# A change to a kernel

A Trainium2 kernel in raw Bass. Each change is traced through the code before it is run; then its result is given, and at the end why.

## The inputs

From the reference program:

~~~python
D_MODEL = 1024
BATCH = 1
SEQ = 512
DEPTH = 2
DEC_BATCH = 8
DEC_SEQ = 8
PAST_LEN = 4096
PAGE_SIZE = 128
HEAD_DIM = 64
RET_WIDTH = D_MODEL // 4
NSA_WIDTH = D_MODEL // 2
GDN_WIDTH = D_MODEL - RET_WIDTH - NSA_WIDTH
MIX_WIDTH = RET_WIDTH + NSA_WIDTH + GDN_WIDTH
RET_HEADS = RET_WIDTH // HEAD_DIM
NSA_HEADS = NSA_WIDTH // HEAD_DIM
NSA_KV_HEADS = 2
NSA_GROUP = NSA_HEADS // NSA_KV_HEADS
GDN_HEADS = GDN_WIDTH // HEAD_DIM
CMP_BLOCK = 32
CMP_STRIDE = 16
SEL_BLOCK = 64
N_SELECT = 16
WINDOW = 512
RET_CHUNK = 64
GDN_CHUNK = 64
CONV_WIDTH = 4
SEL_QBLK = 32
WIN_QBLK = 128
ROPE_THETA = 10000.0
EPS = 1e-6
N_CACHE_SLOTS = 4
PROJ_WIDTH = sum(w for _, w in PROJ_SPLITS)
kernel_name = 'hymba_retention_nsa_gdn_step'
_drawn_inputs = setup_inputs
def setup_inputs(seed: int = 0) -> dict:
    key = jax.random.key(seed)
    ks = jax.random.split(key, 24)
    n_pages = PAST_LEN // PAGE_SIZE
    n_used = DEC_BATCH * n_pages
    n_phys = (5 * n_used + 3) // 4
    win_buf = min(WINDOW, PAST_LEN)
    nrm = lambda k, shape, s: jax.random.normal(k, shape, jnp.float32) * s
    dt = jnp.exp(jax.random.uniform(ks[16], (DEPTH, GDN_HEADS), jnp.float32, math.log(1e-3), math.log(1e-1)))
    return {
        'x_prompt': nrm(ks[0], (BATCH, SEQ, D_MODEL), 1.0),
        'x_sample': nrm(ks[1], (DEC_BATCH, DEC_SEQ, D_MODEL), 1.0),
        'cache_nsa_kv': nrm(ks[2], (DEPTH, n_phys, PAGE_SIZE, N_CACHE_SLOTS, NSA_KV_HEADS, HEAD_DIM), 1.0),
        'page_table': jax.random.permutation(ks[3], n_phys)[:n_used].reshape(DEC_BATCH, n_pages).astype(jnp.int32),
        'state_nsa_win': nrm(ks[4], (DEPTH, DEC_BATCH, win_buf, 2, NSA_KV_HEADS, HEAD_DIM), 1.0),
        'state_ret': nrm(ks[5], (DEPTH, DEC_BATCH, RET_HEADS, HEAD_DIM, HEAD_DIM), 0.5),
        'state_gdn': nrm(ks[6], (DEPTH, DEC_BATCH, GDN_HEADS, HEAD_DIM, HEAD_DIM), 0.1),
        'state_gdn_conv': nrm(ks[7], (DEPTH, DEC_BATCH, CONV_WIDTH - 1, 3 * GDN_WIDTH), 1.0),
        'w_in': nrm(ks[8], (DEPTH, D_MODEL, PROJ_WIDTH), D_MODEL ** -0.5),
        'w_out': nrm(ks[9], (DEPTH, MIX_WIDTH, D_MODEL), MIX_WIDTH ** -0.5),
        'norm_pre': 1.0 + nrm(ks[10], (DEPTH, D_MODEL), 0.02),
        'norm_post': 1.0 + nrm(ks[11], (DEPTH, D_MODEL), 0.02),
        'ret_gn': 1.0 + nrm(ks[12], (DEPTH, RET_WIDTH), 0.02),
        'gdn_norm': 1.0 + nrm(ks[13], (DEPTH, HEAD_DIM), 0.02),
        'gdn_conv': nrm(ks[14], (DEPTH, CONV_WIDTH, 3 * GDN_WIDTH), CONV_WIDTH ** -0.5),
        'gdn_a_log': jnp.log(jax.random.uniform(ks[15], (DEPTH, GDN_HEADS), jnp.float32, 1.0, 16.0)),
        'gdn_dt_bias': dt + jnp.log(-jnp.expm1(-dt)),
        'cmp_w1': nrm(ks[17], (DEPTH, 2, CMP_BLOCK, HEAD_DIM, HEAD_DIM), (CMP_BLOCK * HEAD_DIM) ** -0.5),
        'cmp_b1': nrm(ks[18], (DEPTH, 2, HEAD_DIM), 0.02),
        'cmp_w2': nrm(ks[19], (DEPTH, 2, HEAD_DIM, HEAD_DIM), HEAD_DIM ** -0.5),
    }
def setup_inputs(seed=0):
    import zlib
    import numpy as np
    out = dict(_drawn_inputs(seed))
    spreads = {}
    factors = {'ret_gn': 12.797, 'gdn_norm': 13.052, 'cmp_b1': 37.23, 'cache_nsa_kv': 5.13}
    for name, (base, spread) in spreads.items():
        noise = np.random.default_rng([zlib.crc32(name.encode()), seed]).standard_normal(out[name].shape)
        drawn = base * np.exp(spread * noise) if base else spread * noise
        out[name] = __import__('jax').numpy.asarray(drawn.astype(out[name].dtype))
    for name, factor in factors.items():
        out[name] = (out[name] * factor).astype(out[name].dtype)
    return out
~~~

## The kernel

This version passes the check below. Parts that the changes do not touch are left out, as marked.

~~~python
import concourse.bass as bass
from concourse import mybir
from contextlib import ExitStack, contextmanager
import numpy as np
F32 = mybir.dt.float32
BF16 = mybir.dt.bfloat16
I32 = mybir.dt.int32
ALU = mybir.AluOpType
ACT = mybir.ActivationFunctionType
AX = mybir.AxisListType
D = 1024
SEQ = 512
DEPTH = 2
NB, NT = 8, 8
# ... lines 15 to 17 left out
NH, G, R = 8, 2, 4
WIN = 512
P = 128
KD = D // P
NTILE = 5
ROWS = [P, P, P, P, NB * NT]
# ... lines 24 to 40 left out
COLS = NH * NT
NKEYG = 2 * GT + 1
def constants():
# ... lines 44 to 50 left out
    pos = np.zeros((P, NTILE), np.float32)
# ... lines 52 to 106 left out
    be = np.zeros((P, GT, P))
# ... lines 108 to 122 left out
class Steps:
    def __init__(self, sem, names):
        self.sem, self.names, self.at = sem, list(names), {n: i + 1 for i, n in enumerate(names)}
        assert len(self.at) == len(self.names)
        self.next = 0
    def done(self, eng, name, ins):
        assert self.next < len(self.names) and self.names[self.next] == name, (name, self.names[self.next:self.next + 2])
        self.next += 1
        return ins.then_inc(self.sem, 1)
    def link(self, eng, name, ins):
        self.done(eng, name, ins)
        eng.wait_ge(self.sem, self.next)
    def wait(self, eng, name):
        eng.wait_ge(self.sem, self.at[name])
def b_(ap, axis, shape):
    return ap.unsqueeze(axis).broadcast_to(shape)
def build(nc, A, O):
    es = ExitStack()
    used = []
    def sb(scope, name, shape, dt=F32):
        used.append(name)
        name = name if used.count(name) == 1 else f"{name}_{used.count(name)}"
        return scope.enter_context(nc.sbuf_tensor(name, shape, dt))
    @contextmanager
    def stage(sems):
        with ExitStack() as st:
            got = [st.enter_context(nc.semaphore(n)) for n in sems]
            with nc.Block() as block:
                yield block, got
            for s in got:
                nc.gpsimd.sem_clear(s)
            nc.all_engine_barrier()
# ... lines 155 to 158 left out
    with es:
        X = sb(es, "X", [P, NTILE, D])
        MIX = sb(es, "MIX", [P, NTILE, D])
# ... lines 162 to 184 left out
        def bk(i, a=None):
            ap = bank[i][:, :]
            return ap if a is None else ap.rearrange("p (a b) -> p a b", a=a)
        with stage(["loaded", "filled"]) as (block, (loaded, filled)):
# ... lines 189 to 201 left out
        with nc.Fori(0, DEPTH) as l:
            v = dict(X=X, MIX=MIX, US=US, QRS=QRS, ones=ones, eps=eps, cf=cf, cb=cb, ident=ident, bk=bk, nc=nc, W1=W1, W2=W2, B1=B1,
                     early_columns=en, REGS=REGS)
            layer(nc, A, O, l, sb, stage, v)
        with stage(["written"]) as (block, (written,)):
# ... lines 207 to 211 left out
def layer(nc, A, O, l, sb, stage, v):
    with ExitStack() as scope:
# ... lines 214 to 216 left out
        with ExitStack() as s2:
            Y = [u[:, GQKV:GQKV + CW] for u in U]
            g_log = sb(s2, "g_log", [P, NTILE, H4])
            with ExitStack() as s3:
                project(nc, A, O, l, s3, sb, stage, v, U, Y, g_log)
            with ExitStack() as s3:
                retention(nc, A, O, l, s3, sb, stage, v, U)
            with ExitStack() as s3:
                delta(nc, A, O, l, s3, sb, stage, v, U, Y, g_log)
        with ExitStack() as s2:
            prompt_attention(nc, A, O, l, s2, sb, stage, v, U)
    with ExitStack() as scope:
        sample_attention(nc, A, O, l, scope, sb, stage, v)
    with ExitStack() as scope:
        out_project(nc, A, l, scope, sb, stage, v)
def project(nc, A, O, l, scope, sb, stage, v, U, Y, g_log):
    X, ident, bk, MIX = v['X'], v['ident'], v['bk'], v['MIX']
# ... lines 234 to 236 left out
    NC, RING = len(chunks), 4
    hT = sb(scope, "hT", [P, KD, 4 * P + 64])
    W = sb(scope, "W", [P, RING, 2, 512])
    ss = sb(scope, "ss", [P, NTILE])
# ... lines 241 to 245 left out
    sp_ = sb(scope, "sp_", [P, 3, NTILE, H4])
    nrm = sb(scope, "nrm", [P, NTILE, 8])
# ... lines 248 to 252 left out
    XP, XC = A['conv_p'], A['conv_s']
    every = range(NTILE)
    conv = lambda t: [f"{x}{t}" for x in ("c0", "c1", "c1a", "c2", "c2a", "c3", "c3a")]
    rope_n = lambda r, t: [f"{r}{x}{t}" for x in "ab12"]
    with stage(["gain", "act_s", "dve_s", "pe_s", "w_used", "proj_done", "e_act", "e_dve", "par", "raw", "shift", "rot", "outs"] +
               [f"w{i}" for i in range(RING)]) as \
            (block, (gain, act_s, dve_s, pe_s, w_used, proj_done, e_act, e_dve, par, raw, shift, rot, outs, *wsem)):
        act = Steps(act_s, [f"{n}{t}" for t in every for n in ("sq", "rt")] + ["al"] + [f"gg{t}" for t in every] + [f"bt{t}" for t in every] +
                    ["ab", "ex", "ln"] + [f"ys{t}" for t in every] + [f"gt{t}" for t in every] + [f"ng{t}" for t in every] + ["sq"] +
                    [f"rg{t}" for t in every])
        dve = Steps(dve_s, ["zero", "z1", "z2"] + [f"{n}{t}" for t in every for n in ("rs", "xn", "h0", "h1")] + ["al"] + [f"a1{t}" for t in every] +
                    ["mx"] + conv(0) + ["sg", "gl"] + sum([conv(t) for t in range(1, 5)], []) + sum([rope_n("kv", t) for t in every], []) +
                    [f"{n}{t}" for t in every for n in ("s2", "ss")] + ["rc", "q8"] + [f"nm{t}" for t in every] +
                    sum([rope_n("nq", t) + [f"nqc{t}"] for t in every], []) + sum([rope_n("rq", t) for t in every], []))
        pe = Steps(pe_s, [f"T{t}" for t in every])
        wv = A['w_in'][l].rearrange("(k p) c -> p k c", p=P)
        def have(e, c, t):
            u = c * NTILE + t
            e.wait_ge(e_dve if u % 2 else e_act, u // 2 + 1)
        def copies(e, c, engine):
            for t in every:
                u = c * NTILE + t
                if u % 2 == engine:
# ... lines 276 to 279 left out
                    else:
                        half = (b - a) // 2
                        o, i = U[t][:, a:a + half], bk(u % 8)[0:64, 0:half]
                        nc.vector.tensor_copy(o, i) if engine else nc.scalar.activation(o, i, ACT.Copy)
# ... lines 284 to 286 left out
                    else:
                        nc.scalar.activation(o, i, ACT.Copy).then_inc(e_act, 1)
        @block.sync
        def _(e):
            def weights(c, j):
                a, b = chunks[c]
                if c == 1 or c and j == RING - 1:
                    e.wait_ge(proj_done, c * NTILE)
                elif c:
                    e.wait_ge(w_used, (c - 2) * (RING - 1) + j + 1)
                e.dma_start(W[:, j, :, 0:b - a], wv[:, 2 * j:2 * j + 2, a:b]).then_inc(wsem[j], 16)
            def shifted(t):
                if t:
                    dve.wait(e, f"c3a{t-1}")
                for k in range(1, 4):
                    src = XP[3 - k + t * P:3 - k + (t + 1) * P, :] if t < 4 else XC[:, 3 - k:3 - k + NT, :]
                    e.dma_start(XS[0:ROWS[t], k - 1, :], src).then_inc(shift, 16)
# ... lines 304 to 313 left out
            e.dma_start(gpre[:, :], A['norm_pre'][l].rearrange("(k p) -> p k", p=P), allow_slow_non_contiguous=True).then_inc(gain, 16)
# ... lines 315 to 356 left out
            e.wait_ge(outs, 16 * (3 + 2 * NTILE))
            e.wait_ge(rot, 64)
        @block.scalar
        def _(e):
            for t in every:
                n = ROWS[t]
                x = xn[0:n, t % 2, :]
                if t >= 2:
                    pe.wait(e, f"T{t-2}")
                act.link(e, f"sq{t}", nc.scalar.activation(x, X[0:n, t, :], ACT.Square, accum_out=ss[0:n, t:t + 1]))
                act.link(e, f"rt{t}", nc.scalar.activation(ss[0:n, t:t + 1], ss[0:n, t:t + 1], ACT.Sqrt, scale=1.0 / D, bias=v['eps'][0:n, :]))
# ... lines 368 to 394 left out
            act.done(e, "sq", nc.scalar.activation(nrm[:, :, :], nrm[:, :, :], ACT.Sqrt, bias=v['eps'][:, :]))
# ... lines 396 to 399 left out
        def _(e):
# ... lines 401 to 403 left out
            e.wait_ge(gain, 16)
            for t in every:
                n = ROWS[t]
                act.wait(e, f"rt{t}")
                dve.link(e, f"rs{t}", nc.vector.reciprocal(ss[0:n, t:t + 1], ss[0:n, t:t + 1]))
                dve.done(e, f"xn{t}", nc.vector.tensor_scalar(xn[0:n, t % 2, :], X[0:n, t, :], ss[0:n, t:t + 1], None, ALU.mult))
                pe.wait(e, f"T{t}")
# ... lines 411 to 415 left out
            def rope(nm, t, src, dst, s, w):
                n, m = ROWS[t], w // 32
# ... lines 418 to 420 left out
                sv = src.rearrange("p s (m c) -> p s m c", c=32)
# ... lines 422 to 426 left out
            def convolve(t):
                n, y = ROWS[t], Y[t]
                e.wait_ge(shift, 48 * (t + 1))
                dve.link(e, f"c0{t}", nc.vector.tensor_tensor(y, y, cw[0:n, 3, :], ALU.mult))
# ... lines 431 to 435 left out
            for t in every:
                n = ROWS[t]
# ... lines 438 to 444 left out
            dve.done(e, "gl", nc.vector.tensor_tensor(g_log[:, :, :], sp_[:, 2, :, :], b_(alog[:, :], 1, [P, NTILE, H4]), ALU.mult))
# ... lines 446 to 458 left out
            for t in every:
                n = ROWS[t]
# ... lines 461 to 463 left out
                dve.link(e, f"ss{t}", nc.vector.tensor_reduce(nrm[0:n, t, :], tq, AX.X, ALU.add))
            act.wait(e, "sq")
            dve.link(e, "rc", nc.vector.reciprocal(nrm[:, :, :], nrm[:, :, :]))
            dve.link(e, "q8", nc.vector.tensor_scalar(nrm[:, :, 0:4], nrm[:, :, 0:4], SCALE, None, ALU.mult))
            for t in every:
                n, qk = ROWS[t], heads(Y[t][:, 0:512])
                dve.done(e, f"nm{t}", nc.vector.tensor_tensor(qk, qk, b_(nrm[0:n, t, :], 2, [n, 8, HD]), ALU.mult))
            copies(e, 6, 1)
            for t in every:
                n = ROWS[t]
# ... lines 474 to 487 left out
        def _(e):
            def transpose_rows(t):
                n = ROWS[t]
# ... lines 491 to 495 left out
                pe.done(e, f"T{t}", mm)
            def product(c, t, k):
                a, b = chunks[c]
                if t < 4:
                    return nc.tensor.matmul(bk((c * NTILE + t) % 8)[:, 0:b - a], hT[:, k, t * P:(t + 1) * P],
                                            W[:, k // 2, k % 2, 0:b - a], start=(k == 0), stop=(k == KD - 1))
                half = (b - a) // 2
                for side in range(2):
                    mm = nc.tensor.matmul(bk((c * NTILE + t) % 8)[side * 64:(side + 1) * 64, 0:half], hT[:, k, 4 * P:4 * P + 64],
                                          W[:, k // 2, k % 2, side * half:(side + 1) * half], start=(k == 0), stop=(k == KD - 1))
                return mm
            transpose_rows(0)
            for t in every:
                if t + 1 < NTILE:
# ... lines 510 to 517 left out
            for c in range(1, NC):
                for j in range(RING):
                    e.wait_ge(wsem[j], 16 * (c + 1))
                    for t in every:
                        u = c * NTILE + t
# ... lines 523 to 530 left out
def load_states(e, S, src, loaded, l):
    for h in range(H4):
        hp, o = h // 2, (h % 2) * HD
        e.dma_start(S[o:o + HD, :, hp, o:o + HD], src[l].rearrange("b h d e -> h d b e")[h]).then_inc(loaded, 16)
def retention(nc, A, O, l, scope, sb, stage, v, U):
    TILES = (0, 1, 4, 2, 3)
    ORDER = [("front", 0), ("front", 1)]
    for i in range(NTILE):
        ORDER += [("back", i)] + ([("front", i + 2)] if i + 2 < NTILE else []) + [("norm", i)]
# ... lines 540 to 551 left out
    bk, cf, ident, MIX = v['bk'], v['cf'], v['ident'], v['MIX']
    dn = ["z1", "z2"]
    pn = []
    for what, i, t in ORDER:
        if what == "front":
            dn += [f"{x}{t}" for x in ("qk", "att0", "att1", "kd")]
            dn += ["qm0", "qm1", "vm"] if t == 4 else []
            pn += [f"T{t}", f"a{t}"]
# ... lines 560 to 563 left out
        if what == "norm":
            dn += [f"{x}{t}" for x in ("m", "m2", "ce", "sq", "va", "rc", "n1", "n2", "n3")]
            dn += [f"ss{k}{j}" for k in range(4) for j in "ms"] if t == 4 else []
    with stage(["dve_s", "act_s", "pe_s", "loaded", "gl", "outs"]) as (block, (dve_s, act_s, pe_s, loaded, gl, outs)):
        dve = Steps(dve_s, dn)
        act = Steps(act_s, [f"sq{t}" for t in TILES])
        pe = Steps(pe_s, pn)
# ... lines 571 to 585 left out
        def _(e):
            for t in TILES:
                dve.wait(e, f"va{t}")
                act.done(e, f"sq{t}", nc.scalar.activation(st[0:ROWS[t], 2, :], st[0:ROWS[t], 2, :], ACT.Sqrt,
                                                           scale=1.0 / HD, bias=v['eps'][0:ROWS[t], :]))
        @block.tensor
        def _(e):
            for what, i, t in ORDER:
                u, n = U[t], ROWS[t]
                QK, ATT, KDc = QK_[:, i % 2], ATT_[:, i % 2], KDc_[:, i % 2]
                if what == "front":
# ... lines 597 to 600 left out
                    pe.done(e, f"T{t}", mm)
# ... lines 602 to 641 left out
        def _(e):
# ... lines 643 to 647 left out
            for what, i, t in ORDER:
                u, n, k = U[t], ROWS[t], int(t == 4)
                QK, ATT, KDc = QK_[:, i % 2], ATT_[:, i % 2], KDc_[:, i % 2]
                if what == "front":
                    pe.wait(e, f"T{t}")
# ... lines 653 to 682 left out
                dve.link(e, f"sq{t}", nc.vector.tensor_tensor(T1[0:n, 0:256], Ot[0:n, :], Ot[0:n, :], ALU.mult))
                dve.link(e, f"va{t}", nc.vector.tensor_reduce(st[0:n, 2, :], h3(T1[0:n, 0:256]), AX.X, ALU.add))
                act.wait(e, f"sq{t}")
# ... lines 686 to 689 left out
                if t == 4:
                    for k in range(4):
                        hp, q = divmod(k, 2)
                        t3 = T1[:, :].rearrange("p (a b) -> p a b", a=4)
                        dve.link(e, f"ss{k}m", nc.vector.tensor_tensor(t3, bk(4 + k, 4), b_(pair, 1, [P, 4, P]), ALU.mult))
                        sv = SS[:, 4 * q:4 * q + 4, hp, :]
                        dve.link(e, f"ss{k}s", nc.vector.scalar_tensor_tensor(sv, sv, cf('sdec', 2)[:, 1, hp:hp + 1], t3, ALU.mult, ALU.add))
def delta(nc, A, O, l, scope, sb, stage, v, U, Y, g_log):
# ... lines 698 to 719 left out
    gs_ = sb(scope, "gs", [P, NTILE, 7, H4])
    SL_ = sb(scope, "SL", [P, NTILE, H4, NB])
# ... lines 722 to 729 left out
    bk, cf, ident, MIX = v['bk'], v['cf'], v['ident'], v['MIX']
    heads = lambda t, i: U[t][:, i * 512:(i + 1) * 512].rearrange("p (h c) -> p h c", c=P)
    TT_, ATT_, NTt_ = ([heads(t, i) for t in range(NTILE)] for i in range(3))
    dn, pn, an = ["z1", "z2", "z3"], [], []
    ends = {}
    for what, x in ORDER:
# ... lines 736 to 748 left out
        if what == "ready0":
            dn += [f"{n}{t}" for n in ("kb", "vb", "gb", "g0", "g1", "g3", "gd", "lt", "tr", "tr2")]
            pn += [f"{n}{t}" for n in ("g", "gr", "T")]
# ... lines 752 to 765 left out
        if what == "state3":
            dn += [f"{n}{t}" for n in ("sq", "va", "rc", "n1", "n2", "n3")]
            if t == 4:
                pn += [f"su{t}"]
                dn += [f"ss{i}{j}" for i in range(4) for j in "nms"]
            an += [f"rt{t}"]
        ends[what, t] = dn[-1]
    with stage(["dve_s", "act_s", "pe_s", "loaded", "gl", "outs"]) as (block, (dve_s, act_s, pe_s, loaded, gl, outs)):
        dve, act, pe = Steps(dve_s, dn), Steps(act_s, an), Steps(pe_s, pn)
# ... lines 775 to 799 left out
        def _(e):
            for what, x in ORDER:
                if what == "level":
                    tiles, s, levels = x
                    for t in tiles if s else ():
                        n = ROWS[t]
                        pe.wait(e, f"a{t}.{s}")
                        act.done(e, f"m{t}.{s}", nc.scalar.activation(M1_[t % 2][0:n, :, 0:n], bk(4 + 2 * (t % 2), 4)[0:n, :, 0:n], ACT.Copy))
                    continue
                t = x
                n, gs = ROWS[t], gs_[:, t]
                if what == "ready0":
# ... lines 812 to 815 left out
                    src = bk(1, 4)[:, :, P - 1:P] if t < 4 else bk(1, 4)[:, :, NT - 1:64:NT]
                    act.done(e, f"sl{t}", nc.scalar.activation(SL_[:, t, :, 0:1] if t < 4 else SL_[:, t, :, :], src, ACT.Exp))
# ... lines 818 to 820 left out
                if what == "state3":
                    dve.wait(e, f"va{t}")
                    act.done(e, f"rt{t}", nc.scalar.activation(st[0:n, 2, :], st[0:n, 2, :], ACT.Sqrt, scale=1.0 / HD, bias=v['eps'][0:n, :]))
        @block.tensor
        def _(e):
            before = "z2"
            for what, x in ORDER:
                if what == "level":
                    tiles, s, levels = x
                    for t in tiles:
                        n, lane = ROWS[t], t % 2
# ... lines 832 to 836 left out
                    for t in tiles if s else ():
                        n, lane = ROWS[t], t % 2
# ... lines 839 to 849 left out
                n, k, y = ROWS[t], int(t == 4), Y[t]
# ... lines 851 to 854 left out
                if what == "ready0":
# ... lines 856 to 861 left out
                    for i in range(6):
                        src = y[:, i * P:(i + 1) * P] if i < 4 else kb[0:n, (i - 4) * P:(i - 3) * P]
                        mm = nc.tensor.transpose(bk(2 + i // 4, 4)[:, i % 4, 0:n], src, ident[0:n, 0:n])
                    pe.done(e, f"T{t}", mm)
# ... lines 866 to 912 left out
        def _(e):
# ... lines 914 to 919 left out
            def level_mask(name, t, s):
                n = ROWS[t]
                dve.link(e, name, nc.vector.tensor_tensor(NTs_[t % 2][0:n, :, 0:n], NTt_[t][0:n, :, 0:n],
                                                           b_(cf('level', P)[0:n, s, 0:n], 1, [n, H4, n]), ALU.mult))
            for what, x in ORDER:
                if what == "level":
# ... lines 926 to 933 left out
                    for t in tiles:
                        n, lane = ROWS[t], t % 2
                        T, TT = T_[lane], TT_[t]
                        eye = b_(ident[0:n, 0:n], 1, [n, H4, n])
                        if s < levels - 1:
                            pe.wait(e, f"b{t}.{s}" if s else f"a{t}.{s}")
                            dve.link(e, f"t{t}.{s}", nc.vector.tensor_tensor(T[0:n, :, 0:n], T[0:n, :, 0:n] if s else eye,
# ... lines 941 to 949 left out
                u, n, k, y = U[t], ROWS[t], int(t == 4), Y[t]
                QKT, vb, kd, NTt, ATT, gs = QKT_[:, t % SETS], vb_[:, t % SETS], kd_[:, t % SETS], NTt_[t], ATT_[t], gs_[:, t]
                hb = lambda ap: b_(ap, 2, [n, H4, HD])
                if what == "ready0":
# ... lines 954 to 964 left out
                    pe.wait(e, f"T{t}")
# ... lines 966 to 1004 left out
                if what == "state3":
                    dve.link(e, f"sq{t}", nc.vector.tensor_tensor(T1[0:n, 0:256], Ot[0:n, :], Ot[0:n, :], ALU.mult))
                    dve.link(e, f"va{t}", nc.vector.tensor_reduce(st[0:n, 2, :], h3(T1[0:n, 0:256]), AX.X, ALU.add))
                    act.wait(e, f"rt{t}")
# ... lines 1009 to 1012 left out
                    if t == 4:
                        pe.wait(e, f"su{t}")
                        for i in range(4):
# ... lines 1016 to 1018 left out
                            dve.link(e, f"ss{i}n", nc.vector.tensor_tensor(sv, sv, b_(SLp[:, hp, 4 * q:4 * q + 4], 2, [P, 4, P]), ALU.mult))
                            dve.link(e, f"ss{i}m", nc.vector.tensor_tensor(t3, bk(4 + i, 4), b_(pair, 1, [P, 4, P]), ALU.mult))
                            dve.link(e, f"ss{i}s", nc.vector.tensor_tensor(sv, sv, t3, ALU.add))
class Compress:
    RING = 4
# ... lines 1024 to 1029 left out
    def side_by_side(self, e, dve, pe, i, slot):
        if i >= self.RING:
            pe.wait(e, f"T{i-self.RING}")
# ... lines 1033 to 1035 left out
    def transposes(self, e, pe, act, dve, i):
# ... lines 1037 to 1040 left out
            mm = nc_(self.v).tensor.transpose(self.v['bk'](6 + i % 2, 4)[:, h, :],
                                              self.RP[:, i % self.RING, h, :, :].rearrange("p r d -> p (r d)"), self.v['cf']('by_place'))
        pe.done(e, f"T{i}", mm)
    def copy_out(self, e, act, pe, i):
        pe.wait(e, f"T{i}")
        act.done(e, f"X{i}", nc_(self.v).scalar.activation(
            self.columns()[:, :, :, i, :], self.v['bk'](6 + i % 2).rearrange("p (h s n) -> p s h n", h=2 * G, s=SEG // PAIRS), ACT.Copy))
# ... lines 1048 to 1071 left out
                mm = nc_(v).tensor.matmul(v['bk'](3)[:, 0:ns], v['W2'][:, kv, g, :], hs[:, g, 0:ns], start=(g == 0), stop=(g == G - 1))
# ... lines 1073 to 1075 left out
                    mm = nc_(v).tensor.matmul(v['bk'](3)[0:min(P, ns), c * P + g * HD:c * P + (g + 1) * HD],
                                              hs[:, g, c * P:min(ns, (c + 1) * P)], v['W2'][:, kv, 0, 0:HD], start=True, stop=True)
        pe.done(e, f"C{kv}", mm)
    def half_copy(self, e, act, pe, kv):
# ... lines 1080 to 1082 left out
        act.done(e, f"HT{kv}", nc_(self.v).scalar.activation(self.HT[:, 0:G * self.ns], self.v['bk'](2)[:, 0:G * self.ns], ACT.Copy))
# ... lines 1084 to 1100 left out
def prompt_attention(nc, A, O, l, scope, sb, stage, v, U):
    bk, cb, ident, MIX = v['bk'], v['cb'], v['ident'], v['MIX']
# ... lines 1103 to 1114 left out
    with stage(["dve_s", "act_s", "pe_s", "rows"]) as (block, (dve_s, act_s, pe_s, rows)):
        cp = Compress(v, 2, PG, RP, XT, HT, HS, KC, VC)
        pe = Steps(pe_s, ["T0", "T1", "H0", "J0", "C0", "H1", "J1", "C1"] + [f"{x}{t}" for t in range(4) for x in ("Tq", "Tr", "Tk")])
        act = Steps(act_s, ["X0", "X1", "HT0", "HS0", "HT1", "HS1"] + [f"Tr{t}" for t in range(4)])
        dve = Steps(dve_s, ["z1", "z2", "z3", "R0", "R1", "C0", "k0", "k1", "C1"] + [f"{x}{t}" for t in range(4) for x in ("Tq", "Tk", "Tl")])
# ... lines 1120 to 1151 left out
        def _(e):
# ... lines 1153 to 1158 left out
            for t in range(4):
                pe.wait(e, f"Tr{t}")
                act.done(e, f"Tr{t}", nc.scalar.activation(QT[:, 1, :, t * P:(t + 1) * P], bk(1, 4), ACT.Copy))
        @block.vector
        def _(e):
# ... lines 1164 to 1174 left out
            for t in range(4):
# ... lines 1176 to 1178 left out
                for g in range(G):
                    dve.done(e, f"T{'kl'[g]}{t}", nc.vector.tensor_copy(KT[g * HD:(g + 1) * HD, g, :, t * P:(t + 1) * P], bk(2, 4)[g * HD:(g + 1) * HD, 0:2, :]))
# ... lines 1181 to 1186 left out
    SUM = sb(scope, "SUM", [P, 2, NH])
# ... lines 1188 to 1192 left out
    with stage(["score", "shift", "exped", "turned", "copied_dve", "copied_act", "used", "link_s", "merged"]) as \
            (block, (score, shift, exped, turned, copied_dve, copied_act, used, link_s, merged)):
        copied = [copied_dve, copied_act]
# ... lines 1196 to 1198 left out
        def copy(e, u):
# ... lines 1200 to 1205 left out
            (nc.scalar.activation(o, i, ACT.Copy) if u % 2 else nc.vector.tensor_copy(o, i)).then_inc(copied[u % 2], 1)
        @block.tensor
        def _(e):
# ... lines 1209 to 1217 left out
            def turn(u):
                n = keys(u)
                e.wait_ge(exped, u + 1)
                if u >= 2:
                    e.wait_ge(copied[u % 2], u // 2)
# ... lines 1223 to 1226 left out
            def values(u):
                qt, br, h = units[u]
                g, n, q = h // R, keys(u), u // NH
                e.wait_ge(copied[u % 2], u // 2 + 1)
# ... lines 1231 to 1245 left out
        def _(e):
            for u in range(NU + 2):
                if u >= 2 and u % 2:
                    copy(e, u - 2)
                if u < NU:
# ... lines 1251 to 1255 left out
                    nc.scalar.activation(Pr[:, u % DEEP, 0:n], sbank(u)[:, 0:n], ACT.Exp, scale=SCALE, bias=mx[:, u % DEEP, 1:2],
                                         accum_out=SUM[:, (u // NH) % 2, h:h + 1]).then_inc(exped, 1)
# ... lines 1258 to 1260 left out
            def link(ins):
                links[0] += 1
                ins.then_inc(link_s, 1)
                e.wait_ge(link_s, links[0])
# ... lines 1265 to 1294 left out
def sample_attention(nc, A, O, l, scope, sb, stage, v):
    bk, cf, cb, ident, MIX, US = v['bk'], v['cf'], v['cb'], v['ident'], v['MIX'], v['US']
# ... lines 1297 to 1320 left out
    m1 = sb(scope, "m1", [COLS, 2])
# ... lines 1322 to 1334 left out
    with stage(["dve_s", "pe_s", "kv", "idl"]) as (block, (dve_s, pe_s, kv, idl)):
        dve = Steps(dve_s, ["z0", "z1", "z2", "z3"] + [f"q{i}{g}" for i in range(2) for g in range(G)] + ["k"])
        pe = Steps(pe_s, ["q0", "q1", "k"])
# ... lines 1338 to 1378 left out
    def step(b, attend, compress):
        sems = ["dve_s", "act_s", "pe_s"] + (["win_rows"] if attend else [])
        with stage(sems) as (block, got):
            dve_s, act_s, pe_s = got[0:3]
# ... lines 1383 to 1388 left out
            pe = Steps(pe_s, at("kt0") + two("T", 0) +
                       sum([at(f"ks{j}") + (two("T", 2 * j + 2) if j < 7 else []) + at(*AFTER.get(j, [])) for j in range(8)], []) +
                       at("smt", "snb") + co("H0", "J0", "C0", "c4", "cmt") + at("spa") + co("cnb") + at("ssb") + co("csb", "H1", "sc", "J1", "scT") +
                       at("spv") + co("C1", "cpv"))
            act = Steps(act_s, at("kt0") + two("X", 0) +
# ... lines 1394 to 1397 left out
            dve = Steps(dve_s, co("qp") + at("qb", "kn") + co(*[f"R{i}" for i in range(8)]) + S(0) + two("R", 8) + at("wx0") + two("R", 10) + S(1) +
                        at("wm", "wnd") + two("R", 12) + at("wnm", "ws0") + at("S4") + S(2) + two("R", 14) + at("wps", "wcl", "wrc") + S(3) +
                        at("wo0", "wo1", "sx0", "sx1", "sx2", "sx3", "sm", "snd", "snm", "ss0", "ss1", "ss2", "ss3", "sps") +
                        co("C0", "cx0", "cm", "cnd", "cnm", "cs0", "cps", "ccl", "crc", "pn", "pr0", "pr1") + at("scl", "src") +
# ... lines 1402 to 1462 left out
            def _(e):
                def T(i):
# ... lines 1465 to 1516 left out
                T(0)
                for j in range(8):
                    if attend:
                        key_scores(j)
                    if j < 7:
                        T(2 * j + 2)
# ... lines 1523 to 1603 left out
            def _(e):
# ... lines 1605 to 1611 left out
                def kt(j):
                    pe.wait(e, f"ks{j-1}" if j else "kt0")
                    act.done(e, f"kt{j}", nc.scalar.activation(PSg[:, 4 * j:4 * j + 4, 0:P], bk(3, 4), ACT.Copy))
# ... lines 1615 to 1617 left out
                for j in range(8):
# ... lines 1619 to 1622 left out
                    if attend and j == 1:
                        pe.wait(e, "wt")
                        act.done(e, "wt", nc.scalar.activation(PW[:, :, 0:P], bk(4, 4), ACT.Copy))
# ... lines 1626 to 1629 left out
                if attend:
                    for q in range(4):
                        dve.wait(e, f"ss{q}")
# ... lines 1633 to 1640 left out
            def _(e):
# ... lines 1642 to 1646 left out
                def biggest(a, src):
                    dve.link(e, f"{a}x0", nc.vector.tensor_reduce(MX[:, CHAIN[a][2], :], src.rearrange("p n c -> p c n"), AX.X, ALU.max))
                def to_row(a):
                    M, _, s = CHAIN[a]
                    pe.wait(e, f"{a}mt")
                    dve.link(e, f"{a}m", nc.vector.tensor_reduce(m1[:, s:s + 1], M[0:COLS, 0:P], AX.X, ALU.max))
                    dve.link(e, f"{a}nd", nc.vector.tensor_scalar(nd[:, s, :], ident[0:COLS, 0:COLS], m1[:, s:s + 1], -1.0, ALU.mult, ALU.mult))
                def shift(a, src, o, n):
# ... lines 1655 to 1657 left out
                    dve.done(e, f"{a}s0", nc.vector.tensor_tensor(PB[:, o:o + n, :], src, b_(sm[:, s, 0, :], 1, [P, n, COLS]), ALU.add))
# ... lines 1659 to 1701 left out
                if attend:
# ... lines 1703 to 1705 left out
                    outs('w', 2, here(1))
                    dve.link(e, "sx0", nc.vector.tensor_tensor(MX[:, 0, :], MQ[:, 0, :], PB[:, SEL + 2 * GT, :], ALU.max))
                    for q in range(1, 4):
                        dve.link(e, f"sx{q}", nc.vector.tensor_tensor(MX[:, 0, :], MX[:, 0, :], MQ[:, q, :], ALU.max))
                    to_row('s')
                    pe.wait(e, "snb")
                    dve.link(e, "snm", nc.vector.tensor_copy(sm[:, 0, 0, :], bk(5)[:, P:P + COLS]))
                    for q in range(4):
                        n = 8 if q < 3 else 9
                        ap = PB[:, SEL + 8 * q:SEL + 8 * q + n, :]
                        dve.done(e, f"ss{q}", nc.vector.tensor_tensor(ap, ap, b_(sm[:, 0, 0, :], 1, [P, n, COLS]), ALU.add))
                    sums('s', SEL, NKEYG)
                if compress:
                    cp.keep(e, dve, pe, 0)
                    pe.wait(e, "c4")
                    C = bk(0, 8)[:, 0:2, :]
                    biggest('c', C)
                    to_row('c')
                    shift('c', C, 0, 2)
                    sums('c', 0, 2)
                    inverse('c')
                    dve.link(e, "pn", nc.vector.tensor_tensor(PR[:, 0, :, :], PB[:, 0:2, :], b_(sm[:, 1, 3, :], 1, [P, 2, COLS]), ALU.mult))
                    for c in range(2):
                        dve.done(e, f"pr{c}", nc.vector.tensor_reduce(PR[:, 1, c, 0:16].rearrange("p (g t) -> p g t", g=G),
                                                                       PR[:, 0, c, :].rearrange("p (g r t) -> p g t r", g=G, r=R), AX.X, ALU.add))
                if attend:
                    inverse('s')
                if compress:
                    pe.wait(e, "sc")
                    dve.link(e, "sf", nc.vector.tensor_tensor(top[:, 0, 0:NBLK], bk(7)[0:16, 320:320 + NBLK], cf('force')[0:16, :], ALU.add))
                    dve.link(e, "t1", nc.vector.max(t8[:, 0, :], top[:, 0, 0:NBLK]))
                    dve.link(e, "r1", nc.vector.match_replace(top[:, 1, 0:NBLK], t8[:, 0, :], top[:, 0, 0:NBLK], -1.0))
                    dve.link(e, "t2", nc.vector.max(t8[:, 1, :], top[:, 1, 0:NBLK]))
                    dve.link(e, "r2", nc.vector.match_replace(top[:, 2, 0:NBLK], t8[:, 1, :], top[:, 1, 0:NBLK], -1.0))
                    dve.link(e, "bi", nc.vector.tensor_scalar(top[:, 1, 0:NBLK], top[:, 2, 0:NBLK], -0.5, NEG, ALU.is_gt, ALU.mult))
                if compress:
                    pe.wait(e, "scT")
                    dve.link(e, "bt", nc.vector.tensor_copy(BT[:, :].rearrange("p (g r t) -> p g r t", g=G, r=R),
                                                             bk(7)[0:HD, 400:416].rearrange("p (g t) -> p g t", g=G).unsqueeze(2).broadcast_to([HD, G, R, NT])))
                    cp.keep(e, dve, pe, 1)
                if attend:
                    outs('s', 1, here(1))
                if compress:
                    outs('c', 0, after(1))
    step(-1, False, True)
    with nc.Fori(0, NB - 1) as b:
        step(b, True, True)
    step(NB - 1, True, False)
    with stage([]) as (block, _):
        @block.sync
        def _(e):
            for s in pc_rows[0] + pc_rows[1]:
                e.wait_ge(s, 16 * (2 * NB + 1))
            for s in sel_rows[0] + sel_rows[1]:
                e.wait_ge(s, 32 * NB)
    nc.gpsimd.dma_reset()
    for s in pc_rows[0] + pc_rows[1] + sel_rows[0] + sel_rows[1]:
        nc.gpsimd.sem_clear(s)
    nc.all_engine_barrier()
    NO = sb(scope, "NOs", [64, 3, 512])
    with stage(["dve_s", "pe_s"]) as (block, (dve_s, pe_s)):
        dve = Steps(dve_s, ["m0", "m1", "a1", "m2", "a2", "mix"])
        pe = Steps(pe_s, ["t0", "t1", "t2"])
        @block.tensor
        def _(e):
            for i in range(3):
                for r in range(R):
                    mm = nc.tensor.transpose(bk(i, 4)[0:64, r, :], OT[:, i, r, :, :].rearrange("p b t -> p (b t)"), ident)
                pe.done(e, f"t{i}", mm)
        @block.vector
        def _(e):
            for i in range(3):
                pe.wait(e, f"t{i}")
                dve.link(e, f"m{i}", nc.vector.tensor_tensor(
                    NO[:, i, :].rearrange("p (g r d) -> p g r d", g=G, r=R), bk(i)[0:64, :].rearrange("p (r g d) -> p g r d", r=R, g=G),
                    US[0:64, NGATE + i * NH:NGATE + (i + 1) * NH].rearrange("p (g r) -> p g r", g=G).unsqueeze(3).broadcast_to([64, G, R, HD]), ALU.mult))
                if i:
                    dve.link(e, f"a{i}", nc.vector.tensor_tensor(NO[:, 0, :], NO[:, 0, :], NO[:, i, :], ALU.add))
            dve.link(e, "mix", nc.vector.tensor_tensor(MIX[0:64, 4, 256:768], NO[:, 0, :], US[0:64, NG:NG + 512], ALU.mult))
def out_project(nc, A, l, scope, sb, stage, v):
# ... lines 1786 to 1805 stand in the diff
                n = ROWS[t]
                if t >= 2:
                    dve.wait(e, f"m1{t-2}")
# ... lines 1809 to 1825 stand in the diff
                                          start=(k == 0), stop=(k == KD - 1))
                    if k == KD - 1:
# ... lines 1828 to 1843 stand in the diff
                n = ROWS[t]
                pe.wait(e, f"T{t}")
                for h in range(2):
                    dve.done(e, f"m{h}{t}", nc.vector.tensor_copy(mT[:, 4 * h:4 * h + 4, t * P:t * P + n], bk(2 * (t % 2) + h, 4)[:, :, 0:n]))
# ... lines 1848 to 1854 stand in the diff
                dve.link(e, f"x{t}", nc.vector.tensor_tensor(X[0:n, t, :], X[0:n, t, :], y, ALU.add))
INPUTS = ['x_prompt', 'x_sample', 'cache_nsa_kv', 'page_table', 'state_nsa_win', 'state_ret', 'state_gdn', 'state_gdn_conv',
          'w_in', 'w_out', 'norm_pre', 'norm_post', 'ret_gn', 'gdn_norm', 'gdn_conv', 'gdn_a_log', 'gdn_dt_bias',
          'cmp_w1', 'cmp_b1', 'cmp_w2']
OUTPUTS = [('y_prompt', (1, SEQ, D)), ('y_sample', (NB, NT, D)),
           ('kv_prompt', (DEPTH, 1, SEQ, 4, G, HD)), ('kv_sample', (DEPTH, NB, NT, 4, G, HD)),
           ('win_prompt', (DEPTH, 1, WIN, 2, G, HD)), ('win_sample', (DEPTH, NB, WIN, 2, G, HD)),
           ('ret_prompt', (DEPTH, 1, H4, HD, HD)), ('ret_sample', (DEPTH, NB, H4, HD, HD)),
           ('gdn_prompt', (DEPTH, 1, H4, HD, HD)), ('gdn_sample', (DEPTH, NB, H4, HD, HD)),
           ('conv_prompt', (DEPTH, 1, CONV - 1, CW)), ('conv_sample', (DEPTH, NB, CONV - 1, CW))]
SCRATCH = [('conv_p', (SEQ + 3, CW)), ('conv_s', (NB, NT + 3, CW)), ('q_rot', (SEQ, 1024)), ('new_kv', (NB, NT, CW))]
def kernel(**inputs):
    import ml_dtypes
    import concourse.bacc as bacc
    from concourse.bass_utils import run_bass_kernel_spmd
    nc = bacc.Bacc("TRN2", target_bir_lowering=False, num_devices=1)
    arrays = {n: np.ascontiguousarray(inputs[n]) for n in INPUTS}
    c = constants()
    arrays['cf'] = np.concatenate([c[n] for n in KEPT], 1)
    arrays['ce'] = np.concatenate([a for n, a in c.items() if n not in KEPT], 1)
    arrays['cb'] = np.concatenate(list(bf_constants().values()), 1).astype(ml_dtypes.bfloat16)
    A = {n: nc.dram_tensor(f"in_{n}", a.shape, mybir.dt.from_np(a.dtype), kind="ExternalInput").ap() for n, a in arrays.items()}
    O = {n: nc.dram_tensor(f"out_{n}", s, F32, kind="ExternalOutput").ap() for n, s in OUTPUTS}
    for n, s in SCRATCH:
        A[n] = nc.dram_tensor(f"scratch_{n}", s, F32, kind="Internal").ap()
    build(nc, A, O)
    r = run_bass_kernel_spmd(nc, [{f"in_{n}": a for n, a in arrays.items()}], core_ids=[0])
    return tuple(r.results[0][f"out_{n}"] for n, _ in OUTPUTS)
~~~

## The check

Each version is built for the chip and then run in the instruction-level simulator with its race detector on. The run must end, and the outputs must be finite and agree with the reference within bounds. A version can fail by a data race, a semaphore race, a deadlock, NaN or inf, wrong values, a read of memory that it has not written, or a refusal by the build. The simulator fills memory that was never written with NaN and refuses most reads of bytes that still belong to an earlier tile.

## Change 1, to the kernel above

~~~diff
--- before.py
+++ after.py
@@ -1786,20 +1786,20 @@
     X, MIX, ident, bk = v['X'], v['MIX'], v['ident'], v['bk']
     mT = sb(scope, "mT", [P, KD, 4 * P + 64])
     W = sb(scope, "Wo", [P, KD, D])
-    YO = sb(scope, "YO", [P, 2, D])
+    YO = sb(scope, "YO", [P, NTILE, D])
     sq = sb(scope, "sq", [P, D])
     ss = sb(scope, "ss", [P, NTILE])
     gpost = sb(scope, "gpost", [P, D])
-    with stage(["w_half", "gain", "act_s", "dve_s", "pe_s"]) as (block, (w_half, gain, act_s, dve_s, pe_s)):
-        pe = Steps(pe_s, [f"T{t}" for t in range(NTILE)] + [f"{x}{t}" for t in range(NTILE) for x in ("y0", "y1")])
+    with stage(["w_left", "w_right", "gain", "act_s", "dve_s", "pe_s"]) as (block, (w_left, w_right, gain, act_s, dve_s, pe_s)):
+        pe = Steps(pe_s, [f"T{t}" for t in range(NTILE)] + [f"y{h}{t}" for h in range(2) for t in range(4)] + ["y04", "y14"])
         dve = Steps(dve_s, [f"{x}{t}" for t in range(NTILE) for x in ("m0", "m1")] + [f"{x}{t}" for t in range(NTILE) for x in ("rc", "g", "x")])
-        act = Steps(act_s, [f"{x}{t}" for t in range(NTILE) for x in ("c0", "c1", "sq", "rt")])
+        act = Steps(act_s, [f"c0{t}" for t in range(4)] + [f"{x}{t}" for t in range(4) for x in ("c1", "sq", "rt")] + ["c04", "c14", "sq4", "rt4"])
         @block.sync
         def _(e):
             e.dma_start(gpost[:, :], A['norm_post'][l].partition_broadcast(P)).then_inc(gain, 16)
             wv = A['w_out'][l].rearrange("(k p) c -> p k c", p=P)
             for h in range(2):
-                e.dma_start(W[:, :, h * 512:(h + 1) * 512], wv[:, :, h * 512:(h + 1) * 512]).then_inc(w_half, 16)
+                e.dma_start(W[:, :, h * 512:(h + 1) * 512], wv[:, :, h * 512:(h + 1) * 512]).then_inc((w_left, w_right)[h], 16)
         @block.tensor
         def _(e):
             for t in range(NTILE):
@@ -1809,17 +1809,15 @@
                 for k in range(KD):
                     mm = nc.tensor.transpose(bk(2 * (t % 2) + k // 4, 4)[:, k % 4, 0:n], MIX[0:n, t, k * P:(k + 1) * P], ident[0:n, 0:n])
                 pe.done(e, f"T{t}", mm)
-            e.wait_ge(w_half, 32)
-            for t in range(NTILE):
-                n = ROWS[t]
-                dve.wait(e, f"m1{t}")
-                if t >= 2:
-                    act.wait(e, f"c1{t-2}")
-                for h in range(2) if t < 4 else ():
+            for h in range(2):
+                e.wait_ge((w_left, w_right)[h], 16)
+                for t in range(4):
+                    dve.wait(e, f"m1{t if h == 0 else NTILE - 1}")
                     for k in range(KD):
-                        mm = nc.tensor.matmul(bk(4 + 2 * (t % 2) + h)[0:n, :], mT[:, k, t * P:t * P + n], W[:, k, h * 512:(h + 1) * 512],
+                        mm = nc.tensor.matmul(bk(4 - 4 * h + t), mT[:, k, t * P:(t + 1) * P], W[:, k, h * 512:(h + 1) * 512],
                                               start=(k == 0), stop=(k == KD - 1))
                     pe.done(e, f"y{h}{t}", mm)
+            act.wait(e, "c01")
             for k in range(KD):
                 for h in range(2):
                     mm = nc.tensor.matmul(bk(4 + h)[h * 64:(h + 1) * 64, :], mT[:, k, 4 * P:4 * P + 64], W[:, k, h * 512:(h + 1) * 512],
@@ -1828,16 +1826,23 @@
                         pe.done(e, f"y{h}4", mm)
         @block.scalar
         def _(e):
-            for t in range(NTILE):
+            def copied(h, t):
                 n = ROWS[t]
-                if t >= 2:
-                    dve.wait(e, f"x{t-2}")
-                for h in range(2):
-                    pe.wait(e, f"y{h}{t}")
-                    act.link(e, f"c{h}{t}", nc.scalar.activation(YO[0:n, t % 2, h * 512:(h + 1) * 512],
-                                                                     bk(4 + 2 * (t % 2) + h)[0:n, :] if t < 4 else bk(4 + h)[h * 64:(h + 1) * 64, :], ACT.Copy))
-                act.link(e, f"sq{t}", nc.scalar.activation(sq[0:n, :], YO[0:n, t % 2, :], ACT.Square, accum_out=ss[0:n, t:t + 1]))
+                pe.wait(e, f"y{h}{t}")
+                src = bk(4 - 4 * h + t) if t < 4 else bk(4 + h)[h * 64:(h + 1) * 64, :]
+                act.link(e, f"c{h}{t}", nc.scalar.activation(YO[0:n, t, h * 512:(h + 1) * 512], src, ACT.Copy))
+            def rooted(t):
+                n = ROWS[t]
+                act.link(e, f"sq{t}", nc.scalar.activation(sq[0:n, :], YO[0:n, t, :], ACT.Square, accum_out=ss[0:n, t:t + 1]))
                 act.link(e, f"rt{t}", nc.scalar.activation(ss[0:n, t:t + 1], ss[0:n, t:t + 1], ACT.Sqrt, scale=1.0 / D, bias=v['eps'][0:n, :]))
+            for t in range(4):
+                copied(0, t)
+            for t in range(4):
+                copied(1, t)
+                rooted(t)
+            for h in range(2):
+                copied(h, 4)
+            rooted(4)
         @block.vector
         def _(e):
             for t in range(NTILE):
@@ -1848,7 +1853,7 @@
             e.wait_ge(gain, 16)
             for t in range(NTILE):
                 n = ROWS[t]
-                y = YO[0:n, t % 2, :]
+                y = YO[0:n, t, :]
                 act.wait(e, f"rt{t}")
                 dve.link(e, f"rc{t}", nc.vector.reciprocal(ss[0:n, t:t + 1], ss[0:n, t:t + 1]))
                 dve.link(e, f"g{t}", nc.vector.scalar_tensor_tensor(y, y, ss[0:n, t:t + 1], gpost[0:n, :], ALU.mult, ALU.mult))
~~~

### Trace

1. The diff in order:
   - `YO` grows from `[P, 2, D]` to `[P, NTILE, D]`.
   - Semaphore `w_half` becomes `w_left` and `w_right`.
   - The `pe` names after T0..T4 become y00..y03, y10..y13, y04, y14.
   - The `act` names become c00..c03, then (c1, sq, rt) for t 0..3, then c04, c14, sq4, rt4.
   - Each weight DMA increments its own semaphore.
   - The PE product loop turns half-outer, on banks `4 - 4 * h + t`. The c1 wait is dropped and a c01 wait is added before tile 4.
   - The ACT loop is split into `copied` and `rooted`, and its wait on `x{t-2}` goes.
   - DVE reads `YO[0:n, t, :]`.

2. Space. `YO` goes from 8192 to 20480 bytes per partition. The scope now holds mT 8·576·4 = 18432, Wo 32768, YO 20480, sq 4096, gpost 4096 and ss 20, which is 79892 bytes. Does that exceed a scope already known to fit? `project` runs under the same outer tensors. It has U reaching at least 1536 columns for `heads` plus a 768-wide Y, if the two are disjoint, and four of the five tiles are not outer tensors, so 4·2304·4 = 36864. It adds hT 18432, W 16384 and XS 3·768·4 = 9216. That is 80896 before its smaller tensors. The U width is in a left-out line, but the new scope is below this and the earlier scopes are exited before it opens. Space is not a suspect.

3. Name order, since `Steps.done` asserts it. PE issues T0..T4. For h=0 it issues y00, y01, y02, y03, and for h=1 y10..y13. In the tail, k=7 gives y04 at h=0 and then y14 at h=1. This equals the list, with values T 1..5, y00..y03 6..9, y10..y13 10..13, y04 14 and y14 15. ACT issues c00..c03 (1..4), then c10, sq0, rt0 (5, 6, 7), and so on to rt3 at 16, then c04, c14, sq4, rt4 (17..20). This matches too. All names are distinct: "c01" is h=0, t=1, and "c10" is h=1, t=0.

4. Weights. The DMA for h=0 raises `w_left` to 16 and the one for h=1 raises `w_right` to 16. PE waits `e.wait_ge((w_left, w_right)[h], 16)`, so each wait depends on exactly one DMA. The Trainium skill's DMA page says a full 16 means the data landed, and that two DMAs in flight sharing one semaphore can mislead an intermediate wait. The split avoids that case. Tile 4 reads both halves after both waits. Both DMAs are therefore consumed before the block ends and `sem_clear` runs, and `gain` is waited on by DVE.

5. Left products, h=0. t=0 waits m10 (DVE value 2) and reads `mT[:, k, 0:128]`. t=2 waits m12 (6) and reads 256:384. t=3 waits m13 (8). Their outputs are banks 4, 5, 6 and 7. Transposes use `2 * (t % 2) + k // 4`, only banks 0..3, and DVE copies read those. No bank is shared while late `m` copies are still running. Each product is one full bank of 512 fp32 with its own `start` at k=0.

6. Right products, h=1, in banks 0, 1, 2, 3. Could y10 overwrite bank 0 before DVE has copied T4 from banks 0 and 1? The wait is `dve.wait(e, f"m1{t if h == 0 else NTILE - 1}")`, which is m14 at value 10. m04 and m14 are the last reads of banks 0 and 1, and m03, m13 the last of banks 2 and 3. Value 10 is reached only after all ten copies have incremented, so every transpose bank is released. This also closes the removed `act.wait(c1{t-2})` here: each of the eight products has its own bank, so no earlier product waits to be evacuated.

7. Tile 4 goes back to banks 4 and 5: h=0 writes bank 4 partitions 0:64, and h=1 writes bank 5 partitions 64:128. The previous readers are c00 (bank 4) and c01 (bank 5). `act.wait(e, "c01")` is value 2, and c00 at value 1 was linked before it on the same engine. Are ACT reads of other banks still in flight a concern? c02 and c03 read banks 6 and 7, and c10..c13 read banks 0..3, so none coincides with 4 or 5. Interleaving h inside k opens two groups at once, but in different banks. The PSUM page clears bits per bank and quadrant, so neither `start` erases the other's. mT columns 512:576 come from m04 and m14, and PE has already waited for m14 in the right half.

8. Does the c01 wait form a cycle? c00 needs y00 and c01 needs y01, both issued before the wait. `copied` contains no DVE wait. DVE's m copies need only T values. PE's transposes at t>=2 need m1{t-2}, which needs T{t-2}. Every edge points to earlier work, so no deadlock appears.

9. ACT sources and waits. `copied(0, 2)` waits y02 and reads bank 6. `copied(1, 2)` waits y12 and reads bank 2. `copied(0, 4)` reads bank 4 partitions 0:64 after value 14, and `copied(1, 4)` reads bank 5 partitions 64:128 after value 15. When ACT reads bank 4 at c04, PE may still be writing bank 5 for y14, which is a different bank. The writer formulas match: `bk(4 - 4 * h + t)` on both engines, and `n` is 128 for t < 4, so the unsliced source agrees with the output shape.

10. The removed `dve.wait(x{t-2})` protected the two-slot YO. The slot is now `t`, so c1 for tile 3 writes YO[..., 3, :] while DVE may be on YO[..., 0, :]. No slot is reused inside the stage. `sq{t}` reads 1024 columns: the left half was written by c0{t} and the right by c1{t}, both linked before it. The `sq` scratch is rewritten only by ACT, and each write is linked. `ss` column t is written by the accumulator and rt{t}, and DVE touches the same column only after rt{t}. For t=4 only rows 0:64 are written and read.

11. DVE. rt0 is value 7, rt3 16 and rt4 20. The next access of YO[t] by DVE follows rt{t}, hence both copies and the square. g{t} writes YO in place and x{t} reads it after the link. X changes only on DVE, and ACT and PE do not read X in this stage. The next use lies beyond the stage barrier.

12. Weighing. The riskiest new accesses are the right products in banks 0..3 and the tile 4 reuse of banks 4 and 5. The first is closed by the wait for m14, the second by `act.wait(e, "c01")`. The arithmetic per output is unchanged. No fault has been found, and the forecast is that the version passes.

Verdict before the run: it passes the check (chance of passing: 95 in 100).

### Result

The version passed the check. It also gave the right result on a Trainium2 chip.

## Why change 1 passed

A near version failed with a semaphore race:

~~~text
SemaphoreRace: PE (I-9156) waits for semaphore $193 w_half >= 16, which can be met by SP (I-9104) (incremented it to 16) and also by SP (I-9109) (incremented it to 32): on hardware the wait may pass after either.
~~~

From that version to this one:

~~~diff
--- before.py
+++ after.py
@@ -1791,5 +1791,5 @@
     ss = sb(scope, "ss", [P, NTILE])
     gpost = sb(scope, "gpost", [P, D])
-    with stage(["w_half", "gain", "act_s", "dve_s", "pe_s"]) as (block, (w_half, gain, act_s, dve_s, pe_s)):
+    with stage(["w_left", "w_right", "gain", "act_s", "dve_s", "pe_s"]) as (block, (w_left, w_right, gain, act_s, dve_s, pe_s)):
         pe = Steps(pe_s, [f"T{t}" for t in range(NTILE)] + [f"y{h}{t}" for h in range(2) for t in range(4)] + ["y04", "y14"])
         dve = Steps(dve_s, [f"{x}{t}" for t in range(NTILE) for x in ("m0", "m1")] + [f"{x}{t}" for t in range(NTILE) for x in ("rc", "g", "x")])
@@ -1800,5 +1800,5 @@
             wv = A['w_out'][l].rearrange("(k p) c -> p k c", p=P)
             for h in range(2):
-                e.dma_start(W[:, :, h * 512:(h + 1) * 512], wv[:, :, h * 512:(h + 1) * 512]).then_inc(w_half, 16)
+                e.dma_start(W[:, :, h * 512:(h + 1) * 512], wv[:, :, h * 512:(h + 1) * 512]).then_inc((w_left, w_right)[h], 16)
         @block.tensor
         def _(e):
@@ -1811,5 +1811,5 @@
                 pe.done(e, f"T{t}", mm)
             for h in range(2):
-                e.wait_ge(w_half, 16 * (h + 1))
+                e.wait_ge((w_left, w_right)[h], 16)
                 for t in range(4):
                     dve.wait(e, f"m1{t if h == 0 else NTILE - 1}")
~~~

The easiest place to break was starting the left products before the right half of the weights has landed. Each half now has its own semaphore: `.then_inc((w_left, w_right)[h], 16)` is met by `e.wait_ge((w_left, w_right)[h], 16)`, so only one DMA can satisfy each wait.

The near version put both DMAs on `w_half` and waited `16 * (h + 1)`. Its message names PE I-9156 waiting for `w_half >= 16`, which SP I-9104 or SP I-9109 can meet. That is the h = 0 wait, and the two SP ids are the left and right weight loads, the only instructions that increment `w_half`. The rule is in the message. The Trainium skill's DMA page gives the reason: engines finish independently, so increments from two DMAs in flight can mix into a count of 16 while left weights are missing. The kernel before the change had shared `w_half` too, but waited once for 32, the full total of both loads.

The moved banks hold as well. Right products enter banks 0 to 3 only after `dve.wait(e, f"m1{t if h == 0 else NTILE - 1}")` reaches m14, value 10, after every transpose copy. Tile 4 reuses banks 4 and 5 after `act.wait(e, "c01")`, value 2. The square and the DVE read find each tile's own `YO` slot.

The trace in hindsight. Step 4 decided it: each weight wait depends on exactly one DMA, and the near version's message confirms that this is the point at risk. Steps 6, 7 and 10 close the bank and `YO` reuse, and their values 10 and 2 recount correctly. Step 2's sum of 79892 bytes is right, but its comparison with `project` rests on left-out lines for the widths of U, Y and `XS`; the result settles that the version builds and fits. Step 12 names the bank reuse as riskiest and leaves out the semaphore split that step 4 had closed.

To carry over. When one wait for the combined total of two DMAs is split so that work starts after the first, check that each earlier wait has a semaphore only its own DMA increments, or one on which every other increment is ordered after that wait or after the increments it counts, and that banks newly taken early are waited free by their last reader.
